# A change to a kernel

A Trainium2 kernel in raw Bass. Each change is traced through the code before it is run; then its result is given, and at the end why.

## The inputs

From the reference program:

~~~python
D_MODEL = 1024
BATCH = 1
SEQ = 128
DEPTH = 1
DEC_BATCH = 1
DEC_SEQ = 1024
PAST_LEN = 128
GRID_W = 64
POOL_GROUPS = 4
POOL_GROUP_DIM = D_MODEL // 8
POOL_DIM = POOL_GROUPS * POOL_GROUP_DIM
POOL_WINDOWS = (2, 4, 8, 16)
DN_HEADS = 8
DN_HEAD_DIM = D_MODEL // DN_HEADS
DN_DIM = DN_HEADS * DN_HEAD_DIM
CONV_K = 5
CHUNK = 64
N_BRANCH = 2
N_EXPERTS = 16
EXPERT_DIM = D_MODEL
EC_FACTOR = 2
EPS = 1e-6
OFF_POOL = 0
OFF_Q = OFF_POOL + POOL_DIM
OFF_K = OFF_Q + DN_DIM
OFF_V = OFF_K + DN_DIM
OFF_G = OFF_V + DN_DIM
OFF_BETA = OFF_G + DN_DIM
OFF_ALPHA = OFF_BETA + 2 * DN_HEADS
OFF_MERGE = OFF_ALPHA + 2 * DN_HEADS
IN_COLS = OFF_MERGE + N_BRANCH * D_MODEL
kernel_name = "hybrid_pool_deltanet_ec_diffusion_step"
_drawn_inputs = setup_inputs
def setup_inputs(seed: int = 0) -> dict:
    key = jax.random.key(seed)
    ks = jax.random.split(key, 26)
    f32 = jnp.float32
    def nrm(k, shape, scale):
        return jax.random.normal(k, shape, f32) * scale
    st_shape = (DEC_BATCH, DEPTH, DN_HEADS, DN_HEAD_DIM, DN_HEAD_DIM)
    a_log = jnp.log(jax.random.uniform(ks[10], (DEPTH, 2, DN_HEADS), f32, 1.0, 16.0))
    dt = jax.random.uniform(ks[11], (DEPTH, 2, DN_HEADS), f32, 1e-3, 1e-1)
    dt_bias = dt + jnp.log(-jnp.expm1(-dt))
    return {
        "x_prompt": nrm(ks[0], (BATCH, SEQ, D_MODEL), 1.0),
        "x_sample": nrm(ks[1], (DEC_BATCH, DEC_SEQ, D_MODEL), 1.0),
        "state_dn_fwd": nrm(ks[2], st_shape, 0.5),
        "state_dn_bwd": nrm(ks[3], st_shape, 0.5),
        "c": nrm(ks[4], (DEC_BATCH, D_MODEL), 1.0),
        "c_ctx": nrm(ks[5], (D_MODEL,), 1.0),
        "ada_w": nrm(ks[6], (DEPTH, D_MODEL, 6 * D_MODEL), 0.02),
        "ada_b": nrm(ks[7], (DEPTH, 6 * D_MODEL), 0.02),
        "norm1_g": 1.0 + nrm(ks[8], (DEPTH, D_MODEL), 0.05),
        "norm2_g": 1.0 + nrm(ks[9], (DEPTH, D_MODEL), 0.05),
        "w_in": nrm(ks[12], (DEPTH, D_MODEL, IN_COLS), D_MODEL ** -0.5),
        "pool_w": nrm(ks[13], (DEPTH, POOL_GROUPS, POOL_GROUP_DIM, POOL_GROUP_DIM), POOL_GROUP_DIM ** -0.5),
        "pool_scale": 1.0 + nrm(ks[14], (DEPTH, POOL_DIM), 0.1),
        "pool_proj": nrm(ks[15], (DEPTH, POOL_DIM, D_MODEL), POOL_DIM ** -0.5),
        "dn_conv": nrm(ks[16], (DEPTH, CONV_K, 3 * DN_DIM), CONV_K ** -0.5),
        "dn_a_log": a_log,
        "dn_dt_bias": dt_bias,
        "dn_onorm_g": 1.0 + nrm(ks[17], (DEPTH, DN_HEAD_DIM), 0.05),
        "dn_proj": nrm(ks[18], (DEPTH, DN_DIM, D_MODEL), DN_DIM ** -0.5),
        "w_out": nrm(ks[19], (DEPTH, D_MODEL, D_MODEL), D_MODEL ** -0.5),
        "router_w": nrm(ks[20], (DEPTH, D_MODEL, N_EXPERTS), D_MODEL ** -0.5),
        "exp_w_gate": nrm(ks[21], (DEPTH, N_EXPERTS, D_MODEL, EXPERT_DIM), D_MODEL ** -0.5),
        "exp_w_up": nrm(ks[22], (DEPTH, N_EXPERTS, D_MODEL, EXPERT_DIM), D_MODEL ** -0.5),
        "exp_w_down": nrm(ks[23], (DEPTH, N_EXPERTS, EXPERT_DIM, D_MODEL), EXPERT_DIM ** -0.5),
        "final_norm_g": 1.0 + nrm(ks[24], (D_MODEL,), 0.05),
    }
def setup_inputs(seed=0):
    import zlib
    import numpy as np
    out = dict(_drawn_inputs(seed))
    spreads = {}
    factors = {'state_dn_fwd': 6.441,
     'state_dn_bwd': 5.19,
     'norm2_g': 3.198,
     'pool_scale': 2.74,
     'dn_onorm_g': 7.294}
    for name, (base, spread) in spreads.items():
        noise = np.random.default_rng([zlib.crc32(name.encode()), seed]).standard_normal(out[name].shape)
        drawn = base * np.exp(spread * noise) if base else spread * noise
        out[name] = jnp.asarray(drawn.astype(out[name].dtype))
    for name, factor in factors.items():
        out[name] = (out[name] * factor).astype(out[name].dtype)
    return out
~~~

## The kernel

This version passes the check below. Parts that the changes do not touch are left out, as marked.

~~~python
from contextlib import ExitStack
import numpy as np
import concourse.bass as bass
from concourse import mybir
ALU = mybir.AluOpType
ACT = mybir.ActivationFunctionType
F32 = mybir.dt.float32
F16 = mybir.dt.float16
U32 = mybir.dt.uint32
AX_X = mybir.AxisListType.X
P = 128
D = 1024
KD = D // P
CTX, LAT = 128, 1024
T = CTX + LAT
NT = T // P
H = 8
# ... lines 18 to 21 left out
TAPS = 5
PAD = TAPS // 2
# ... lines 24 to 39 left out
LEVELS = (2, 4, 8, 16, 32, 64)
SIDE = 2 * KD + NG
SIDE_LOOP = 2 * (H - 1)
PW = CTX + LAT + 4 * PAD
CW = PW - 2 * PAD
LAT0 = CTX + 2 * PAD
LN_EXP = "natural_log_exp_and_others"
# ... lines 47 to 55 left out
def tcol(t):
    return 0 if t == 0 else LAT0 + (t - 1) * P
def build(nc, a, out_p, out_s, out_sf, out_sb, dbg=None, stop=99):
    ctx = ExitStack()
    with ctx:
        sems = {}
        def sem(name):
            if name not in sems:
                sems[name] = ctx.enter_context(nc.semaphore(name))
            return sems[name]
# ... lines 66 to 75 left out
        def take(n):
            o = at_word[0]
            at_word[0] += n
            assert at_word[0] <= WORDS, (at_word[0], WORDS)
            return arena[:, o:o + n]
# ... lines 81 to 89 left out
        ident_h, nident_h = (take(P // 2).bitcast(F16) for _ in range(2))
# ... lines 91 to 101 left out
        tab = {n: take(NT * 2 * H).rearrange("p (t d) -> p t d", t=NT)
# ... lines 103 to 111 left out
        raw = [take(PW) for _ in range(3)]
        qkvg = [take(PW) for _ in range(4)]
        qT, kT, vT, gateT = qkvg
        v3 = lambda x: x.rearrange("p (t c) -> p t c", t=NT)
        half = lambda: v3(take(T // 2).bitcast(F16))
        grow = [take(T) for _ in range(2)]
        dm_flat = [take(T) for _ in range(2)]
        kq_flat = [take(T) for _ in range(2)]
        dm, kq = [v3(x) for x in dm_flat], [v3(x) for x in kq_flat]
        ATTN_AT = at_word[0] - BT_AT
# ... lines 122 to 134 stand in the diff
        HEADS_END_MAX = HEADS_END
        at_word[0] = BT_AT + ATTN_AT
# ... lines 137 to 143 left out
        SET = 2 * D
# ... lines 145 to 179 left out
            sp.dma_start(w_bd, a["w_in"][0].rearrange("(k p) n -> p k n", p=P)[:, :, OFF_BETA:OFF_MERGE]).then_inc(sem("bd_in"), 16)
# ... lines 181 to 410 left out
        TRI = (banks[0:3], banks[3:6])
# ... lines 412 to 422 left out
        def filled(eng, h, d, name, g):
            eng.wait_ge(sem(f"filled{d}"), h * (3 * len(USES[d])) + 3 * use(d, name) + g + 1)
# ... lines 425 to 432 left out
        def all_drained(eng, h, d, name):
            eng.wait_ge(drained_sem(d, name), drained_count(h, d, name, 2))
        def alone(eng):
            eng.sem_inc(sem("waits_kept"), 1)
# ... lines 437 to 464 stand in the diff
                if not (order is FIRST and place <= 2):
                    pe.wait_ge(sem("pj_drained"), place - 2)
            w = w_head[MAT[name[0]]] if name[0] in MAT else w_side["ABCDEF".index(name[0]) % 2]
            ins = nc.tensor.matmul(unit_bank(order, name)[:, 0:n], w[:, k, :], hT3[:, k, at:at + n], start=(k == 0), stop=(k == KD - 1))
            if k == KD - 1:
                ins.then_inc(sem("pj_filled"), 1)
        def projections(pe, h, order):
            for name in order:
                for k in range(KD):
                    project(pe, h, order, name, k)
                    yield
        SPANS_RAW = (PAD, LAT0 + PAD, LAT0 + PAD + 512)
        SPANS_CONV = (0, LAT0, LAT0 + 512)
        def evac_unit(act, h, order, name, place=None):
            span = int(name[1])
            at, n = SPAN[span]
            bank = unit_bank(order, name)
            if place is None:
                place = order.index(name) + 1 if order is FIRST else unit_at(h, name)
            act.wait_ge(sem("pj_filled"), place)
            if name[0] == "g":
                dst = gateT[:, SPANS_CONV[span]:SPANS_CONV[span] + n]
            elif name[0] in MAT:
# ... lines 488 to 494 stand in the diff
        def load_side(sp, tile):
            col = OFF_MERGE + tile * P if not (isinstance(tile, int) and tile >= 2 * KD) else OFF_POOL + (tile - 2 * KD) * P
            par = tile % 2 if isinstance(tile, int) else None
            sp.dma_start(w_side[par], a["w_in"][0].rearrange("(k p) n -> p k n", p=P)[:, :, col:col + P]).then_inc(sem(f"w_side_in{par}"), 16)
        def load_side_loop(sp, h, x):
            sp.dma_start(w_side[x], a["w_in"][0].rearrange("(k p) n -> p k n", p=P)[:, :, bass.ds(OFF_MERGE + (2 * h + x) * P, P)]).then_inc(sem(f"w_side_in{x}"), 16)
        def store_side(sp, h, name, tile, x):
            sp.wait_ge(sem("pj_drained"), unit_at(h, name))
            rows = side_dram[tile * P:(tile + 1) * P, :] if isinstance(tile, int) else side_dram[bass.ds(tile * P, P), :]
            sp.dma_start(rows, side[x]).then_inc(sem(f"side_out{x}"), 16)
        def load_w(sp, h, j):
            off = (OFF_Q, OFF_K, OFF_V, OFF_G)[j]
            sp.dma_start(w_head[j], a["w_in"][0].rearrange("(k p) n -> p k n", p=P)[:, :, bass.ds(off + h * P, P)]).then_inc(sem(f"w_in{j}"), 16)
        def load_decay_and_state(sp, h, what="both"):
            for d in range(2):
                if what != "state":
                    sp.dma_start(grow[d], g_dram[bass.ds(h + d * H, 1), :].to_broadcast([P, T])).then_inc(sem(f"head_in{d}"), 16)
                if what != "decay":
# ... lines 513 to 519 stand in the diff
            sp.dma_start(b_dram[bass.ds(h * P, P), :], kq_flat[1]).then_inc(sem("b_out"), 16)
        def sync4(sp):
            sp.dma_start(small[0:1, 29:32], a["consts"][0][0:1, 0:3]).then_inc(sem("b_out"), 16)
            load_decay_and_state(sp, 0, "decay")
            sp.wait_ge(sem("scan_done"), 1)
            load_decay_and_state(sp, 0, "state")
# ... lines 526 to 545 stand in the diff
            store_side(sp, h, "B2", SIDE_LOOP + 1, 1)
            load_side(sp, SIDE_LOOP + 3)
            sp.wait_ge(sem("conv_done"), 3 * H)
            sp.wait_ge(sem("qd_ready"), 2 * H)
            sp.wait_ge(sem("attn_ready"), 2 * H)
# ... lines 551 to 557 left out
            for d in range(2):
                sp.wait_ge(sem(f"o_drained{d}"), H * NT)
# ... lines 560 to 577 stand in the diff
                    for i in range(3):
                        last = nc.tensor.transpose(TRI[d][g][:, i * P:(i + 1) * P], (kT, vT)[d][:, tcol(3 * g + i):tcol(3 * g + i) + P], ident)
                    last.then_inc(sem(f"filled{d}"), 1)
            for d, name in enumerate(("kk", "kq")):
                if d == 1:
                    pe.wait_ge(sem("q_normed"), h + 1)
                for g in range(3):
                    drained(pe, h, d, name, g)
                    for i in range(3):
# ... lines 587 to 593 stand in the diff
                    drained(pe, h, d, "LT", g)
# ... lines 595 to 600 stand in the diff
                    for i in range(3):
                        last = nc.tensor.transpose(TRI[d][g].bitcast(F16)[:, i * P:(i + 1) * P], src[d][:, 3 * g + i, :], ident_h)
                    last.then_inc(sem(f"filled{d}"), 1)
            def products(d, name, terms):
                for g in range(3):
                    drained(pe, h, d, name, g)
                    for i in range(3):
                        for n, (lhs, rhs) in enumerate(terms):
                            last = nc.tensor.matmul(TRI[d][g][:, i * P:(i + 1) * P], lhs if lhs.shape[1] == P else lhs[:, 3 * g + i, :],
# ... lines 610 to 666 stand in the diff
                    last = nc.tensor.transpose(TRI[0][g][:, i * P:(i + 1) * P], kq[0][:, 3 * g + i, :], ident)
                last.then_inc(sem("filled0"), 1)
# ... lines 669 to 732 stand in the diff
                    src = TRI[d][g] if dt == F32 else TRI[d][g].bitcast(dt)
# ... lines 734 to 786 stand in the diff
                for t in range(NT):
# ... lines 788 to 793 stand in the diff
                for g in range(3):
                    nc.vector.tensor_tensor(Yf[d][:, 3 * g:3 * g + 3, :], kq[0][:, 3 * g:3 * g + 3, :], dm[d][:, 3 * g:3 * g + 3, :], ALU.mult).then_inc(sem("lt_ready"), 1)
            for d in range(2):
                nc.vector.tensor_copy(Xs[d], ident_h.unsqueeze(1).to_broadcast([P, NT, P])).then_inc(sem("X_eye"), 1)
            for d in range(2):
                for g in range(3):
# ... lines 800 to 815 stand in the diff
                    nc.vector.tensor_copy(flat(Zs[1], g), TRI[1][g][:, 0:384]).then_inc(sem("drained1_dve"), 1)
            for lv, b in enumerate(LEVELS):
                copy1(f"Z{b}")
                for d in range(2):
                    for g in range(3):
                        filled(dve, h, d, f"P{b}", g)
# ... lines 822 to 827 stand in the diff
                    filled(dve, h, d, "fix", g)
# ... lines 829 to 849 stand in the diff
            nc.vector.tensor_tensor(kq[0], kq[0], orow.unsqueeze(2).to_broadcast([P, NT, P]), ALU.mult).then_inc(sem("o_normed"), 1)
            on = cols[:, ROW_ONORM:ROW_ONORM + 1]
            b_out = bT3[:, H - 1, :] if last_h else kq_flat[1]
            dve.wait_ge(sem("gate_ready"), h + 1)
            for g in range(3):
                filled(dve, h, 0, "oT", g)
                if g == 0:
                    nc.vector.scalar_tensor_tensor(b_out[:, 0:P], TRI[0][0][:, 0:P], on, gateT[:, 0:P], ALU.mult, ALU.mult)
                    nc.vector.scalar_tensor_tensor(b_out[:, P:3 * P], TRI[0][0][:, P:3 * P], on, gateT[:, LAT0:LAT0 + 2 * P], ALU.mult, ALU.mult).then_inc(sem("drained0_dve"), 1)
                else:
                    at = tcol(3 * g)
# ... lines 861 to 876 stand in the diff
                pool.wait_ge(sem("decay_exp"), 2 * h + d + 1)
                alone(pool)
                nc.gpsimd.affine_select(out=dm[d], in_=dm[d], compare_op=ALU.is_ge, fill=0.0, base=0,
                                        pattern=[[0, NT], [sgn, P]], channel_multiplier=-sgn).then_inc(sem("decay_masked"), 1)
            for d in range(2):
# ... lines 882 to 897 stand in the diff
                pool.wait_ge(sem(f"o_drained{d}"), (h + 1) * NT)
            nc.gpsimd.tensor_tensor(kq[0], kq[0], kq[1], ALU.add).then_inc(sem("o_added"), 1)
            pool.wait_ge(sem("o_added"), h + 1)
            nc.gpsimd.tensor_tensor(kq[1], kq[0], kq[0], ALU.mult).then_inc(sem("o_squared"), 1)
        def prologue_pe(pe):
            units = projections(pe, 0, FIRST)
            def unit():
                for _ in range(KD):
                    next(units)
# ... lines 907 to 929 left out
            unit()
# ... lines 931 to 938 stand in the diff
                    evac_unit(act, 0, FIRST, name)
# ... lines 940 to 954 left out
        def prologue_dve(dve):
# ... lines 956 to 971 left out
            for tap in range(TAPS):
# ... lines 973 to 978 stand in the diff
        @block.sync
# ... lines 980 to 1015 left out
def later(nc, a, v, out_p, out_s, dbg, stop):
    dve_steps = v["dve_steps"]
    alone, reach, at_step = v["alone"], v["reach"], v["at_step"]
    sem, take, at_word, banks, arena = v["sem"], v["take"], v["at_word"], v["banks"], v["arena"]
# ... lines 1020 to 1056 left out
    CH = T // NTC
# ... lines 1058 to 1065 left out
    def sync5(sp):
# ... lines 1067 to 1072 left out
        sp.wait_ge(sem("scan_done"), H + 1)
        for x in range(2):
            sp.wait_ge(sem(f"side_out{x}"), 16 * (H + 3))
# ... lines 1076 to 1082 stand in the diff
            sp.dma_start(u, side_dram[(2 * KD + g) * P:(2 * KD + g + 1) * P, :]).then_inc(sem("pool_src_in"), 16)
            sp.dma_start(inv, a["inv_count"][g:g + 1, :].to_broadcast([P, T])).then_inc(sem("pool_src_in"), 16)
# ... lines 1085 to 1144 left out
        for b, (at, n) in enumerate(COLS):
# ... lines 1146 to 1156 left out
    def dve5(dve):
# ... lines 1158 to 1193 left out
        def means(g):
# ... lines 1195 to 1207 left out
            dve.wait_ge(sem("pool_src_in"), 32 * g + 48)
            step(nc.vector.tensor_tensor(mean, mean, inv, ALU.mult))
# ... lines 1210 to 1216 stand in the diff
        nc.vector.memset(rowbuf[0], 0.0)
        nc.vector.memset(ctxbuf[0], 0.0).then_inc(*reach("halo_zero"))
# ... lines 1219 to 1228 left out
    def dve6(dve):
# ... lines 1230 to 1236 left out
        def mix_sum(n):
            dt, c = (n - MIX_UNITS) // NTC, n % NTC
            dve.wait_ge(sem("mix_prod"), n - MIX_UNITS + 1)
            at = dt * T + c * CH
# ... lines 1241 to 1287 left out
    GROUPS = (range(0, NL2), range(NL2, 2 * NL2), range(2 * NL2, NT))
# ... lines 1289 to 1530 left out
        nc.gpsimd.indirect_dma_start(xs_l, None, xn_dram, bass.IndirectOffsetOnAxis(ap=idx_now[0][:, 0:1], axis=0)).then_inc(sem("xs_in"), 16)
# ... lines 1532 to 1535 left out
        nc.gpsimd.indirect_dma_start(x2_dram, bass.IndirectOffsetOnAxis(ap=idx_now[1][:, 0:1], axis=0), ys_l, None, compute_op=ALU.add).then_inc(sem("scattered"), 16)
        nc.gpsimd.indirect_dma_start(x2_quarters, bass.IndirectOffsetOnAxis(ap=idx_now[1][0:QROWS, 1:2], axis=0), ys_c[0:QROWS, :], None, compute_op=ALU.add).then_inc(sem("scattered"), 16)
# ... lines 1538 to 1666 left out
    def sync10(sp):
# ... lines 1668 to 1671 left out
        for t in range(NT):
            dst = out_p[0] if t == 0 else out_s[0, (t - 1) * P:t * P, :]
            sp.wait_ge(sem("yf_ready"), t + 1)
# ... lines 1675 to 1681 stand in the diff
        for t in range(NT):
            if t in BY_VECTOR:
                act.wait_ge(sem("sq_summed"), BY_VECTOR.index(t) + 1)
# ... lines 1685 to 1755 left out
    for lv in range(7):
# ... lines 1757 to 1780 left out
~~~

## The check

Each version is built for the chip and then run in the instruction-level simulator with its race detector on. The run must end, and the outputs must be finite and agree with the reference within bounds. A version can fail by a data race, a semaphore race, a deadlock, NaN or inf, wrong values, a read of memory that it has not written, or a refusal by the build. The simulator fills memory that was never written with NaN and refuses most reads of bytes that still belong to an earlier tile.

## Change 1, to the kernel above

~~~diff
--- before.py
+++ after.py
@@ -122,13 +122,14 @@
         EARLY = ATTN_AT - 2 * T
         attnT = [v3(take(T)) for _ in range(2)]
         ktok, vtok = v3(take(T)), v3(take(T))
-        vb = [v3(take(T)) for _ in range(2)]
+        vb = [v3(take(T)), vtok]
         Yf = [v3(take(T)) for _ in range(2)]
         nL, nLlo = [half() for _ in range(2)], [half() for _ in range(2)]
         Xs, Ys, Zs = ([half() for _ in range(2)] for _ in range(3))
         S = [[take(P) for _ in range(2)] for _ in range(2)]
         w_side = [take(KD * P).rearrange("p (k n) -> p k n", k=KD) for _ in range(2)]
         side = [take(T) for _ in range(2)]
+        k_next = take(PW)
         scan = dm_flat[0][:, 0:6 * P].rearrange("p (s d c) -> p s d c", s=3, d=2)
         orow = small[:, 8:8 + NT]
         HEADS_END = at_word[0]
@@ -437,28 +438,39 @@
         def tile_at(d, t):
             return t if d == 0 or t == 0 else NT - t
         SPAN = ((0, CTX), (CTX, 512), (CTX + 512, 512))
-        FIRST = ("q0", "q1", "v0", "v1", "k0", "k1", "q2", "v2", "k2", "g0", "g1")
-        ORDER = ("g2", "q0", "q1", "q2", "v0", "A0", "k0", "B0", "A1", "A2", "v1", "v2", "B1", "k1", "B2", "k2", "g0", "g1")
-        ORDER_LAST = ("g2",) + tuple(f"{x}{i}" for x in "ABCDEF" for i in range(3))
+        FIRST = ("q0", "q1", "v0", "v1", "k0", "k1", "q2", "v2", "k2")
+        ORDER = ("q1", "q0", "v0", "k0", "g0", "q2", "A0", "B0", "v1", "v2", "k1", "k2", "g1", "g2", "A1", "A2", "B1", "B2")
+        ORDER_LAST = ("g1", "g0", "A0", "B0", "g2", "A1", "A2", "B1", "B2") + tuple(f"{x}{i}" for x in "CDEF" for i in range(3))
+        FILLS = {"start": 3, "nk": 5, "nq": 12, "kk": 12, "LT": 16, "Y2f": 8, "Y2b": 8, "res": 2, "fix": 4}
+        FILLS |= {f"Z{b}": 3 for b in LEVELS} | {f"P{b}": 3 for b in LEVELS}
+        FILLS |= {f"scan{t}{x}": 1 for t in range(1, NT) for x in "abc"}
+        PLACES = ["start", "nk", "nq", "kk", "LT", "Y2f", "Y2b"] + [f"{x}{b}" for b in LEVELS for x in "ZP"] + ["res", "fix"]
+        PLACES += [f"scan{t}{x}" for t in range(1, NT) for x in "abc"] + ["end"]
+        def units_until(order, place):
+            if place == "end":
+                return len(order)
+            return sum(FILLS[p] for p in PLACES[:PLACES.index(place) + 1]) // KD
+        def units_of(order, place):
+            i = PLACES.index(place)
+            return order[(units_until(order, PLACES[i - 1]) if i else 0):units_until(order, place)]
         UNITS = len(ORDER)
+        UNITS_MAX = len(ORDER_LAST)
         MAT = {"q": 0, "k": 1, "v": 2, "g": 3}
         CONV_TURN = (3, 0, 2, 1)
         def unit_at(h, name):
             return UNITS * h + len(FIRST) + 1 + (ORDER_LAST if isinstance(h, int) and h == H - 1 else ORDER).index(name)
-        def made_at(h, name):
-            if isinstance(h, int) and h == 0:
-                return FIRST.index(name) + 1
-            return UNITS * h + (len(FIRST) + 1 + ORDER.index(name) - UNITS)
         def unit_bank(order, name):
             return banks[6 + ((0 if order is FIRST else len(FIRST)) + order.index(name)) % 2]
+        def tile_units(order, tile):
+            return [n for n in order if n[0] == tile]
         def project(pe, h, order, name, k):
             span = int(name[1])
             at, n = SPAN[span]
             place = order.index(name) + 1 if order is FIRST else unit_at(h, name)
             if k == 0:
-                if span == 0:
+                if name == tile_units(order, name[0])[0]:
                     if name[0] in MAT:
-                        pe.wait_ge(sem(f"w_in{MAT[name[0]]}"), 16 if order is FIRST else 16 * (h + 2))
+                        pe.wait_ge(sem(f"w_in{MAT[name[0]]}"), 16 if order is FIRST else 16 * (h + (1 if name[0] == "g" else 2)))
                     else:
                         x = "ABCDEF".index(name[0])
                         pe.wait_ge(sem(f"w_side_in{x % 2}"), 16 * (h + 1 + x // 2))
@@ -488,7 +500,7 @@
                 dst = raw[MAT[name[0]]][:, SPANS_RAW[span]:SPANS_RAW[span] + n]
             else:
                 x = "ABCDEF".index(name[0])
-                if span == 0:
+                if name == tile_units(order, name[0])[0]:
                     act.wait_ge(sem(f"side_out{x % 2}"), 16 * (h + 1 + x // 2))
                 dst = side[x % 2][:, at:at + n]
             nc.scalar.activation(dst, bank[:, 0:n], ACT.Copy).then_inc(sem("pj_drained"), 1)
@@ -513,7 +525,7 @@
                     sp.dma_start(S[d][1], (a["state_dn_fwd"], a["state_dn_bwd"])[d].rearrange("b l h k v -> (b l h k) v")[bass.ds(h * P, P), :]).then_inc(sem(f"head_in{d}"), 16)
         def store_states(sp, h):
             for d in range(2):
-                sp.wait_ge(sem(f"S_upd{d}"), h * (NT + 1) + 2)
+                sp.wait_ge(sem(f"S_upd{d}"), h * NT + 1)
                 sp.dma_start((out_sf, out_sb)[d].rearrange("b l h k v -> (b l h k) v")[bass.ds(h * P, P), :], S[d][0]).then_inc(sem(f"S_out{d}"), 16)
         def store_b(sp, h):
             sp.wait_ge(sem("b_ready"), h + 1)
@@ -526,20 +538,31 @@
             for x in range(2):
                 load_side(sp, x)
                 sp.sem_inc(sem(f"side_out{x}"), 16)
-            with sp.Fori(0, H - 1) as h:
-                sp.wait_ge(sem("pj_filled"), UNITS * h + FIRST.index("k2") + 1)
-                for j in range(3):
-                    load_w(sp, h + 1, j)
+                sp.sem_inc(sem(f"S_out{x}"), 16)
+            def load_qvk(h):
+                for j in (0, 2, 1):
+                    load_w(sp, h, j)
+            def head(h):
+                if not isinstance(h, int):
+                    sp.wait_ge(sem("pj_filled"), unit_at(h, "k2"))
+                    load_qvk(h + 2)
                 sp.wait_ge(sem("pj_filled"), unit_at(h, "g2"))
                 load_w(sp, h + 1, 3)
+                store_states(sp, h)
                 store_side(sp, h, "A2", 2 * h, 0)
                 load_side_loop(sp, h + 1, 0)
-                store_states(sp, h)
+                for d in range(2):
+                    sp.wait_ge(sem(f"o_drained{d}"), (h + 1) * NT)
+                    sp.wait_ge(sem(f"S_upd{d}"), (h + 1) * NT)
+                load_decay_and_state(sp, h + 1)
                 store_side(sp, h, "B2", 2 * h + 1, 1)
                 load_side_loop(sp, h + 1, 1)
                 store_b(sp, h)
-                sp.wait_ge(sem("scan_done"), h + 2)
-                load_decay_and_state(sp, h + 1)
+            sp.wait_ge(sem("pj_filled"), len(FIRST))
+            load_qvk(1)
+            with sp.Fori(0, H - 2) as h:
+                head(h)
+            head(H - 2)
             h = H - 1
             store_side(sp, h, "A2", SIDE_LOOP, 0)
             load_side(sp, SIDE_LOOP + 2)
@@ -560,18 +583,19 @@
             sp.wait_ge(sem("b_out"), 16 * H)
             sp.dma_start(bT3[:, 0:H - 1, :], b_dram[0:(H - 1) * P, :].rearrange("(k p) t -> p k t", p=P)).then_inc(sem("b_in"), 16)
         def body_pe(pe, h, last_h=False):
-            side_work = projections(pe, h, ORDER_LAST if last_h else ORDER)
-            def fill(n):
-                for _ in range(n):
+            order = ORDER_LAST if last_h else ORDER
+            side_work = projections(pe, h, order)
+            def fill(place):
+                for _ in range(FILLS.get(place, UNITS_MAX * KD)):
                     next(side_work, None)
-            fill(8)
+            fill("start")
             pe.wait_ge(sem("scan_done"), h + 1)
-            for d, name in enumerate(("nq", "nk")):
-                pe.wait_ge(sem("sq_ready"), 2 * h + d + 1)
+            for d, name in ((1, "nk"), (0, "nq")):
+                pe.wait_ge(sem("sq_ready"), 2 * h + 2 - d)
                 for b, (at, n) in enumerate(SPAN):
                     nc.tensor.matmul(TRI[d][b][:, 0:n], ones, dm_flat[d][:, at:at + n], start=True, stop=True).then_inc(sem(f"filled{d}"), 1)
-                fill(8)
-            for d, name in ((1, "vT"), (0, "kT")):
+                fill(name)
+            for d, name in ((0, "kT"), (1, "vT")):
                 pe.wait_ge(sem("k_normed" if d == 0 else "v_ready"), h + 1)
                 for g in range(3):
                     drained(pe, h, d, name, g)
@@ -587,7 +611,7 @@
                         at = tcol(3 * g + i)
                         last = nc.tensor.matmul(TRI[d][g][:, i * P:(i + 1) * P], kT[:, at:at + P], (kT, qT)[d][:, at:at + P], start=True, stop=True)
                     last.then_inc(sem(f"filled{d}"), 1)
-            fill(4)
+            fill("kk")
             for d in range(2):
                 for g in range(3):
                     pe.wait_ge(sem("lt_ready"), 6 * h + 3 * d + g + 1)
@@ -595,6 +619,7 @@
                     for i in range(3):
                         last = nc.tensor.transpose(TRI[d][g][:, i * P:(i + 1) * P], Yf[d][:, 3 * g + i, :], ident)
                     last.then_inc(sem(f"filled{d}"), 1)
+            fill("LT")
             def turn(d, name, src):
                 for g in range(3):
                     drained(pe, h, d, name, g)
@@ -610,57 +635,66 @@
                                                     rhs if rhs.shape[1] == P else rhs[:, 3 * g + i, :],
                                                     start=(n == 0), stop=(n == len(terms) - 1))
                     last.then_inc(sem(f"filled{d}"), 1)
-            fill(24 if last_h else 46)
             for d in range(2):
                 pe.wait_ge(sem("X_init"), 6 * h + 3 * d + 3)
                 turn(d, "Y2", Xs)
-                if d == 0:
-                    fill(3)
+                fill(("Y2f", "Y2b")[d])
             for lv, b in enumerate(LEVELS):
                 for d in range(2):
                     products(d, f"Z{b}", [(nL[d], Ys[d])])
-                fill(3)
+                fill(f"Z{b}")
                 for d in range(2):
                     products(d, f"P{b}", [(Xs[d], Zs[d])])
-                fill(2)
+                fill(f"P{b}")
                 for d in range(2):
                     turn(d, f"X{b}", Ys)
             for d in range(2):
                 pe.wait_ge(sem("nLlo_ready"), 2 * h + d + 1)
-                products(d, "res", [(nL[d], Ys[d]), (nLlo[d], Ys[d]), (nident_h, Ys[d]), (ident_h, ident_h)])
+                products(d, "res", [(nL[d], Ys[d]), (nLlo[d], Ys[d]), (ident_h, ident_h)])
+            fill("res")
             for d in range(2):
                 products(d, "fix", [(Xs[d], Zs[d])])
-            for d in range(2):
-                all_drained(pe, h, d, "fix")
-                pe.wait_ge(sem("qd_ready"), 2 * h + d + 1)
-                pe.wait_ge(sem("attn_ready"), 2 * h + d + 1)
-            fill(3)
-            n_fills = 30 if last_h else 14
-            scan_fills = [(t, i) for t in range(NT) for i in range(3)]
-            scan_fills = [scan_fills[j * len(scan_fills) // n_fills] for j in range(n_fills)]
-            for t in range(NT):
+            fill("fix")
+            def predict(t):
                 for d in range(2):
-                    s, ti = S[d][min(t, 1)], tile_at(d, t)
-                    at = tcol(ti)
-                    pe.wait_ge(sem(f"S_upd{d}"), h * (NT + 1) + t + 1)
                     if t == 1:
                         pe.wait_ge(sem(f"head_in{d}"), 32 * h + 32)
-                    nc.tensor.matmul(TRI[d][0][:, 0:P], kT[:, at:at + P], s, start=True, stop=True).then_inc(sem(f"kS_filled{d}"), 1)
-                fill(scan_fills.count((t, 0)))
+                        all_drained(pe, h, d, "fix")
+                    else:
+                        pe.wait_ge(sem(f"S_upd{d}"), h * NT + t)
+                    at = tcol(tile_at(d, t))
+                    nc.tensor.matmul(TRI[d][0][:, 0:P], kT[:, at:at + P], S[d][1], start=True, stop=True).then_inc(sem(f"kS_filled{d}"), 1)
+            def correct(t):
                 for d in range(2):
-                    pe.wait_ge(sem(f"R_ready{d}"), h * NT + t + 1)
-                    nc.tensor.matmul(TRI[d][1][:, 0:P], Yf[d][:, tile_at(d, t), :], scan[:, 0, d, :], start=True, stop=True).then_inc(sem(f"vn_filled{d}"), 1)
-                fill(scan_fills.count((t, 1)))
+                    if t == 0:
+                        pe.wait_ge(sem("vb_ready"), 2 * h + d + 1)
+                    else:
+                        pe.wait_ge(sem(f"R_ready{d}"), h * (NT - 1) + t)
+                    nc.tensor.matmul(TRI[d][1][:, 0:P], Yf[d][:, tile_at(d, t), :], vb[d][:, 0, :] if t == 0 else scan[:, 0, d, :], start=True, stop=True).then_inc(sem(f"vn_filled{d}"), 1)
+            def advance(t):
                 for d in range(2):
-                    s, ti = S[d][min(t, 1)], tile_at(d, t)
+                    ti = tile_at(d, t)
                     pe.wait_ge(sem(f"vn_ready{d}"), h * NT + t + 1)
-                    nc.tensor.matmul(TRI[d][0][:, 0:P], ktok[:, ti, :], scan[:, 2, d, :], start=True, stop=True)
+                    nc.tensor.matmul(TRI[d][0][:, P:2 * P] if t == 0 else TRI[d][0][:, 0:P], ktok[:, ti, :], scan[:, 2, d, :], start=True, stop=True)
                     if t > 0:
                         pe.wait_ge(sem(f"o_drained{d}"), h * NT + t)
-                    nc.tensor.matmul(TRI[d][2][:, 0:P], grow[d][:, ti * P:(ti + 1) * P], s, start=True, stop=False)
-                    nc.tensor.matmul(TRI[d][2][:, 0:P], attnT[d][:, ti, :], scan[:, 1, d, :], start=False, stop=True).then_inc(sem(f"o_filled{d}"), 1)
-                fill(scan_fills.count((t, 2)))
-            fill(UNITS * KD)
+                        pe.wait_ge(sem("qd_ready"), 2 * h + d + 1)
+                        nc.tensor.matmul(TRI[d][2][:, 0:P], grow[d][:, ti * P:(ti + 1) * P], S[d][1], start=True, stop=False)
+                    pe.wait_ge(sem("attn_ready"), 2 * h + d + 1)
+                    nc.tensor.matmul(TRI[d][2][:, 0:P], attnT[d][:, ti, :], scan[:, 1, d, :], start=(t == 0), stop=True).then_inc(sem(f"o_filled{d}"), 1)
+            predict(1)
+            correct(0)
+            fill("scan1a")
+            advance(0)
+            for t in range(1, NT):
+                if t > 1:
+                    predict(t)
+                    fill(f"scan{t}a")
+                correct(t)
+                fill(f"scan{t}b")
+                advance(t)
+                fill(f"scan{t}c")
+            fill("end")
             pe.wait_ge(sem("o_normed"), h + 1)
             for g in range(3):
                 for i in range(3):
@@ -669,64 +703,54 @@
         def flat(x, g):
             return x[:, 3 * g:3 * g + 3, :].rearrange("p t c -> p (t c)")
         def body_act(act, h, last_h=False):
-            def evac(*names):
-                for name in names:
-                    evac_unit(act, h, ORDER_LAST if last_h else ORDER, name)
+            order = ORDER_LAST if last_h else ORDER
+            def evac(place):
+                for name in units_of(order, place):
+                    evac_unit(act, h, order, name)
             def silu(j):
-                if j < 3:
-                    act.wait_ge(sem("conv_done"), 3 * h + CONV_TURN.index(j))
-                else:
-                    act.wait_ge(sem("pj_drained"), unit_at(h, "g2"))
+                act.wait_ge(sem("conv_done"), 3 * h + CONV_TURN.index(j))
+                alone(act)
                 for n, at in ((CTX, 0), (LAT, LAT0)):
-                    last = nc.scalar.activation(qkvg[j][:, at:at + n], qkvg[j][:, at:at + n], ACT.Silu)
+                    last = nc.scalar.activation(qkvg[j][:, at:at + n], (k_next if j == 1 else qkvg[j])[:, at:at + n], ACT.Silu)
                 if j == 2:
                     last.then_inc(sem("v_ready"), 1)
-                elif j == 3:
-                    last.then_inc(sem("gate_ready"), 1)
                 else:
                     last.then_inc(sem("qk_silu"), 1)
-                    act.wait_ge(sem("qk_silu"), 2 * h + j + 1)
+                    act.wait_ge(sem("qk_silu"), 2 * h + 2 - j)
                     nc.scalar.activation(dm_flat[j][:, 0:CTX], qkvg[j][:, 0:CTX], ACT.Square)
                     nc.scalar.activation(dm_flat[j][:, CTX:T], qkvg[j][:, LAT0:LAT0 + LAT], ACT.Square).then_inc(sem("sq_ready"), 1)
+            silu(1)
             silu(0)
             silu(2)
+            act.preload_act_table_set(LN_EXP)
             act.wait_ge(sem("scan_done"), h + 1)
-            for name in ("g0", "g1"):
-                evac_unit(act, h, ORDER, name, made_at(h, name))
-            silu(1)
-            evac("g2")
-            silu(3)
-            evac("A0" if last_h else "q0")
-            act.preload_act_table_set(LN_EXP)
-            for d in range(2):
+            evac("start")
+            for d in (1, 0):
                 for b, (at, n) in enumerate(SPAN):
                     filled(act, h, d, ("nq", "nk")[d], b)
                     nc.scalar.activation(dm_flat[d][:, at:at + n], TRI[d][b][:, 0:n], ACT.Ln, bias=eps_c).then_inc(sem(f"drained{d}_act"), 1)
-            for d in (1, 0):
                 all_drained(act, h, d, ("nq", "nk")[d])
                 nc.scalar.activation(dm_flat[d], dm_flat[d], ACT.Exp, scale=-0.5, bias=qscale_c if d == 0 else 0.0).then_inc(sem("rnorm"), 1)
-            evac("A1" if last_h else "q1")
+                evac(("nq", "nk")[d])
             for g in range(3):
                 filled(act, h, 0, "kT", g)
                 nc.scalar.activation(flat(ktok, g), TRI[0][g][:, 0:384], ACT.Copy).then_inc(sem("drained0_act"), 1)
+            for d in range(2):
+                act.wait_ge(sem("gdiff"), 2 * h + d + 1)
+                nc.scalar.activation(dm_flat[d], dm_flat[d], ACT.Exp).then_inc(sem("decay_exp"), 1)
             act.wait_ge(sem("b_out"), 16 * h + 16)
             for d in range(2):
                 for g in range(3):
                     filled(act, h, d, ("kk", "kq")[d], g)
                     nc.scalar.activation(kq_flat[d][:, g * 384:(g + 1) * 384], TRI[d][g][:, 0:384], ACT.Copy).then_inc(sem(f"drained{d}_act"), 1)
-            for d in range(2):
-                act.wait_ge(sem("gdiff"), 2 * h + d + 1)
-                nc.scalar.activation(dm_flat[d], dm_flat[d], ACT.Exp).then_inc(sem("decay_exp"), 1)
+            evac("kk")
             for d in range(2):
                 nc.scalar.activation(grow[d], grow[d], ACT.Exp).then_inc(sem("grow_exp"), 1)
             for d in range(2):
                 for g in range(3):
                     act.wait_ge(sem("nl_masked"), 6 * h + 3 * d + g + 1)
                     nc.scalar.activation(flat(nL[d], g), flat(Yf[d], g), ACT.Copy).then_inc(sem("nL_ready"), 1)
-            if last_h:
-                evac("A2", "B0", "B1")
-            else:
-                evac("q2", "v0", "A0", "k0", "B0", "A1")
+            evac("LT")
             def copy(d, name, dst, dt=F32):
                 for g in range(3):
                     filled(act, h, d, name, g)
@@ -734,53 +758,64 @@
                     nc.scalar.activation(flat(dst[d], g), src[:, 0:384], ACT.Copy).then_inc(sem(f"drained{d}_act"), 1)
             for d in range(2):
                 copy(d, "Y2", Ys, F16)
-            for lv, b in enumerate(LEVELS):
+                evac(("Y2f", "Y2b")[d])
+            for b in LEVELS:
                 copy(0, f"Z{b}", Zs)
+                evac(f"Z{b}")
+                evac(f"P{b}")
                 for d in range(2):
                     copy(d, f"X{b}", Xs, F16)
-                done = (("B2",), ("C0",), ("C1",), (), ("C2",), ()) if last_h else (("A2",), (), ("v1",), ("v2",), (), ("B1",))
-                evac(*done[lv])
             copy(0, "res", Zs)
-            done_scan = {0: ("D0",), 2: ("D1",), 5: ("D2",), 7: ("E0",)} if last_h else {1: ("k1",), 6: ("B2",)}
-            for t in range(NT):
+            evac("res")
+            evac("fix")
+            def new_values(t):
                 for d in range(2):
                     ti = tile_at(d, t)
                     act.wait_ge(sem(f"vn_filled{d}"), h * NT + t + 1)
                     nc.scalar.activation(scan[:, 2, d, :], TRI[d][1][:, 0:P], ACT.Copy, scale=tab["kd"][:, ti, bass.ds(h + d * H, 1)])
                     nc.scalar.activation(scan[:, 1, d, :], TRI[d][1][:, 0:P], ACT.Copy).then_inc(sem(f"vn_ready{d}"), 1)
+            def outputs(t):
                 for d in range(2):
                     act.wait_ge(sem(f"o_filled{d}"), h * NT + t + 1)
                     nc.scalar.activation(kq[d][:, tile_at(d, t), :], TRI[d][2][:, 0:P], ACT.Copy).then_inc(sem(f"o_drained{d}"), 1)
-                evac(*done_scan.get(t, ()))
-            if last_h:
-                evac("E1", "E2", "F0", "F1", "F2")
-            else:
-                evac("k2")
+            new_values(0)
+            evac("scan1a")
+            outputs(0)
+            for t in range(1, NT):
+                if t > 1:
+                    evac(f"scan{t}a")
+                new_values(t)
+                evac(f"scan{t}b")
+                outputs(t)
+                evac(f"scan{t}c")
+            evac("end")
             act.wait_ge(sem("o_sumsq"), h + 1)
             nc.scalar.activation(orow, orow, ACT.Ln, scale=1.0 / P, bias=eps_c).then_inc(sem("o_ln"), 1)
             act.wait_ge(sem("o_ln"), h + 1)
             nc.scalar.activation(orow, orow, ACT.Exp, scale=-0.5).then_inc(sem("o_rstd"), 1)
+            act.wait_ge(sem("pj_drained"), unit_at(h, "g2"))
+            alone(act)
+            for n, at in ((CTX, 0), (LAT, LAT0)):
+                last = nc.scalar.activation(gateT[:, at:at + n], gateT[:, at:at + n], ACT.Silu)
+            last.then_inc(sem("gate_ready"), 1)
+        conv_to = (qT, k_next, vT)
         def conv_tap(dve, h, j, tap):
             if tap == 0:
-                dve.wait_ge(sem("pj_drained"), made_at(h, ("q2", "k2", "v2")[j]))
+                name = ("q2", "k2", "v2")[j]
+                dve.wait_ge(sem("pj_drained"), FIRST.index(name) + 1 if isinstance(h, int) and h == 0 else unit_at(h - 1, name))
             else:
                 dve.wait_ge(sem("tap_done"), h * (3 * (TAPS - 1)) + (CONV_TURN.index(j) - 1) * (TAPS - 1) + tap)
             w = conv_w[:, bass.ds(tap * 3 * H + j * H + h, 1)]
             if tap == 0:
-                ins = nc.vector.tensor_scalar(qkvg[j][:, 0:CW], raw[j][:, 0:CW], w, None, ALU.mult)
+                ins = nc.vector.tensor_scalar(conv_to[j][:, 0:CW], raw[j][:, 0:CW], w, None, ALU.mult)
             else:
-                ins = nc.vector.scalar_tensor_tensor(qkvg[j][:, 0:CW], raw[j][:, tap:tap + CW], w, qkvg[j][:, 0:CW], ALU.mult, ALU.add)
+                ins = nc.vector.scalar_tensor_tensor(conv_to[j][:, 0:CW], raw[j][:, tap:tap + CW], w, conv_to[j][:, 0:CW], ALU.mult, ALU.add)
             ins.then_inc(sem("tap_done" if tap < TAPS - 1 else "conv_done"), 1)
         def body_dve(dve, h, last_h=False):
-            for tap in range(TAPS):
-                conv_tap(dve, h, 1, tap)
             for d, name in ((1, "k_normed"), (0, "q_normed")):
                 dve.wait_ge(sem("rnorm"), 2 * h + 2 - d)
                 nc.vector.tensor_tensor(qkvg[d][:, 0:CTX], qkvg[d][:, 0:CTX], dm_flat[d][:, 0:CTX], ALU.mult)
                 nc.vector.tensor_tensor(qkvg[d][:, LAT0:LAT0 + LAT], qkvg[d][:, LAT0:LAT0 + LAT], dm_flat[d][:, CTX:T], ALU.mult).then_inc(sem(name), 1)
-            for g in range(3):
-                filled(dve, h, 1, "vT", g)
-                nc.vector.tensor_copy(flat(vtok, g), TRI[1][g][:, 0:384]).then_inc(sem("drained1_dve"), 1)
             for d in range(2):
                 dve.wait_ge(sem(f"head_in{d}"), 32 * h + 32)
                 dve.wait_ge(sem("q_normed" if d == 0 else "k_normed"), h + 1)
@@ -788,6 +823,9 @@
                     last = nc.vector.tensor_scalar(dm_flat[d][:, t * P:(t + 1) * P], grow[d][:, t * P:(t + 1) * P],
                                                    tab["gc"][:, t, bass.ds(h + d * H, 1)], 0.0, ALU.subtract, ALU.min)
                 last.then_inc(sem("gdiff"), 1)
+            for g in range(3):
+                filled(dve, h, 1, "vT", g)
+                nc.vector.tensor_copy(flat(vtok, g), TRI[1][g][:, 0:384]).then_inc(sem("drained1_dve"), 1)
             for d in range(2):
                 dve.wait_ge(sem("decay_masked"), 2 * h + d + 1)
                 all_drained(dve, h, 0, "kk")
@@ -800,16 +838,16 @@
                     filled(dve, h, d, "LT", g)
                     nc.vector.tensor_tensor(Yf[d][:, 3 * g:3 * g + 3, :], TRI[d][g][:, 0:384].rearrange("p (t c) -> p t c", t=3),
                                             tab["nbeta"][:, 3 * g:3 * g + 3, bass.ds(h + d * H, 1)].to_broadcast([P, 3, P]), ALU.mult).then_inc(sem(f"drained{d}_dve"), 1)
-            for d in range(2):
-                dve.wait_ge(sem("grow_exp"), 2 * h + d + 1)
-                nc.vector.tensor_tensor(grow[d][:, 0:CTX], qT[:, 0:CTX], grow[d][:, 0:CTX], ALU.mult)
-                nc.vector.tensor_tensor(grow[d][:, CTX:T], qT[:, LAT0:LAT0 + LAT], grow[d][:, CTX:T], ALU.mult).then_inc(sem("qd_ready"), 1)
             dve.wait_ge(sem("X_eye"), 2 * h + 2)
             for d in range(2):
                 for g in range(3):
                     dve.wait_ge(sem("nL_ready"), 6 * h + 3 * d + g + 1)
                     alone(dve)
                     nc.vector.copy_predicated(Xs[d][:, 3 * g:3 * g + 3, :], masks[:, d, 0, :].unsqueeze(1).to_broadcast([P, 3, P]), nL[d][:, 3 * g:3 * g + 3, :]).then_inc(sem("X_init"), 1)
+            for d in range(2):
+                dve.wait_ge(sem("grow_exp"), 2 * h + d + 1)
+                nc.vector.tensor_tensor(grow[d][:, 0:CTX], qT[:, 0:CTX], grow[d][:, 0:CTX], ALU.mult)
+                nc.vector.tensor_tensor(grow[d][:, CTX:T], qT[:, LAT0:LAT0 + LAT], grow[d][:, CTX:T], ALU.mult).then_inc(sem("qd_ready"), 1)
             def copy1(name):
                 for g in range(3):
                     filled(dve, h, 1, name, g)
@@ -822,6 +860,11 @@
                         alone(dve)
                         nc.vector.copy_predicated(Ys[d][:, 3 * g:3 * g + 3, :], masks[:, 1 - d, lv + 1, :].unsqueeze(1).to_broadcast([P, 3, P]),
                                                   TRI[d][g][:, 0:384].rearrange("p (t c) -> p t c", t=3)).then_inc(sem(f"drained{d}_dve"), 1)
+                if lv == 0:
+                    all_drained(dve, h, 1, "kq")
+                    dve.wait_ge(sem("qd_ready"), 2 * h + 2)
+                if not last_h and lv < TAPS:
+                    conv_tap(dve, h + 1, 0, lv)
             copy1("res")
             for d in range(2):
                 for g in range(3):
@@ -829,21 +872,36 @@
                     nc.vector.tensor_tensor(flat(Yf[d], g), TRI[d][g][:, 0:384], flat(Ys[d], g), ALU.add).then_inc(sem(f"drained{d}_dve"), 1)
             for d in range(2):
                 dve.wait_ge(sem("vb_ready"), 2 * h + d + 1)
-            for t in range(NT):
+            def remainder(t):
                 for d in range(2):
                     ti = tile_at(d, t)
-                    dve.wait_ge(sem(f"kS_filled{d}"), h * NT + t + 1)
+                    dve.wait_ge(sem(f"kS_filled{d}"), h * (NT - 1) + t)
                     nc.vector.scalar_tensor_tensor(scan[:, 0, d, :], TRI[d][0][:, 0:P], tab["nbeg"][:, ti, bass.ds(h + d * H, 1)],
                                                    vb[d][:, ti, :], ALU.mult, ALU.add).then_inc(sem(f"R_ready{d}"), 1)
-                if not last_h:
-                    conv_tap(dve, h + 1, 2 * (t // TAPS), t % TAPS)
+            def state(t):
                 for d in range(2):
                     ti = tile_at(d, t)
-                    s = S[d][min(t, 1)]
                     dve.wait_ge(sem(f"o_filled{d}"), h * NT + t + 1)
-                    nc.vector.scalar_tensor_tensor(s, s, tab["dl"][:, ti, bass.ds(h + d * H, 1)], TRI[d][0][:, 0:P], ALU.mult, ALU.add).then_inc(sem(f"S_upd{d}"), 1)
+                    if t == 0:
+                        dve.wait_ge(sem(f"S_out{d}"), 16 * h + 16)
+                        nc.vector.tensor_copy(S[d][0], TRI[d][0][:, P:2 * P]).then_inc(sem(f"S_upd{d}"), 1)
+                    else:
+                        nc.vector.scalar_tensor_tensor(S[d][1], S[d][1], tab["dl"][:, ti, bass.ds(h + d * H, 1)], TRI[d][0][:, 0:P], ALU.mult, ALU.add).then_inc(sem(f"S_upd{d}"), 1)
+            taps = [(j, tap) for j in (2, 1) for tap in range(TAPS)]
+            def tap():
+                if not last_h:
+                    conv_tap(dve, h + 1, *taps.pop(0))
+            remainder(1)
+            tap()
+            state(0)
+            tap()
+            state(1)
+            for t in range(2, NT):
+                remainder(t)
+                tap()
+                state(t)
             if not last_h:
-                conv_tap(dve, h + 1, 2, TAPS - 1)
+                conv_tap(dve, h + 1, 1, TAPS - 1)
             dve.wait_ge(sem("o_squared"), h + 1)
             nc.vector.tensor_reduce(orow, kq[1], AX_X, ALU.add).then_inc(sem("o_sumsq"), 1)
             dve.wait_ge(sem("o_rstd"), h + 1)
@@ -861,16 +919,10 @@
                     nc.vector.scalar_tensor_tensor(b_out[:, 3 * g * P:(3 * g + 3) * P], TRI[0][g][:, 0:3 * P], on, gateT[:, at:at + 3 * P], ALU.mult, ALU.mult).then_inc(sem("drained0_dve"), 1)
             nc.vector.memset(small[:, 5:6], 0.0).then_inc(sem("b_ready"), 1)
             nc.vector.memset(small[:, 3:4], 0.0).then_inc(sem("scan_done"), 1)
-            for d in range(2):
-                dve.wait_ge(sem(f"S_out{d}"), 16 * h + 16)
-                nc.vector.memset(S[d][0], 0.0).then_inc(sem(f"S_upd{d}"), 1)
         def dve4_first(dve):
             dve.wait_ge(sem("mod_saved"), 16 * (NCG // 2))
             dve.wait_ge(sem("g_saved"), 16)
             nc.vector.memset(small[:, 3:4], 0.0).then_inc(sem("scan_done"), 1)
-            dve.wait_ge(sem("scan_done"), 1)
-            for d in range(2):
-                nc.vector.memset(S[d][0], 0.0).then_inc(sem(f"S_upd{d}"), 1)
         def body_pool(pool, h):
             for d in range(2):
                 sgn = 1 - 2 * d
@@ -882,16 +934,19 @@
                 for g in range(3):
                     pool.wait_ge(drained_sem(d, "LT"), drained_count(h, d, "LT", g))
                     alone(pool)
-                    nc.gpsimd.affine_select(out=Yf[d][:, 3 * g:3 * g + 3, :], in_=Yf[d][:, 3 * g:3 * g + 3, :], compare_op=ALU.not_equal, fill=0.0, base=0,
+                    nc.gpsimd.affine_select(out=Yf[d][:, 3 * g:3 * g + 3, :], in_=Yf[d][:, 3 * g:3 * g + 3, :], compare_op=ALU.not_equal, fill=-1.0, base=0,
                                             pattern=[[0, 3], [-1, P]], channel_multiplier=1).then_inc(sem("nl_masked"), 1)
             for d in range(2):
+                all_drained(pool, h, 1, f"P{LEVELS[d]}")
+                pool.wait_ge(sem("nL_ready"), 6 * h + 3 * d + 3)
+                nc.gpsimd.tensor_tensor(nLlo[d], Yf[d], nL[d], ALU.subtract).then_inc(sem("nLlo_ready"), 1)
+            for d in range(2):
+                all_drained(pool, h, 1, f"P{LEVELS[2 + d]}")
                 pool.wait_ge(sem("decay_masked"), 2 * h + d + 1)
                 all_drained(pool, h, 1, "kq")
                 nc.gpsimd.tensor_tensor(attnT[d], kq[1], dm[d], ALU.mult).then_inc(sem("attn_ready"), 1)
             for d in range(2):
-                pool.wait_ge(sem("nL_ready"), 6 * h + 3 * d + 3)
-                nc.gpsimd.tensor_tensor(nLlo[d], Yf[d], nL[d], ALU.subtract).then_inc(sem("nLlo_ready"), 1)
-            for d in range(2):
+                all_drained(pool, h, 1, f"P{LEVELS[4 + d]}")
                 all_drained(pool, h, 1, "vT")
                 nc.gpsimd.tensor_tensor(vb[d], vtok, tab["beta"][:, :, bass.ds(h + d * H, 1)].to_broadcast([P, NT, P]), ALU.mult).then_inc(sem("vb_ready"), 1)
             for d in range(2):
@@ -931,8 +986,6 @@
             pe_decay_rows(pe)
             ada_set(pe, 2, range(3, 8))
             pe_gate2(pe)
-            unit()
-            unit()
         def prologue_act(act):
             def evacs(*names):
                 for name in names:
@@ -973,6 +1026,8 @@
                 conv_tap(dve, 0, 2, tap)
             dve_part(dve, 2)
             dve_gate2(dve)
+            for tap in range(TAPS):
+                conv_tap(dve, 0, 1, tap)
             dve4_first(dve)
         RES = dict(locals())
         from_later = later(nc, a, RES, out_p, out_s, dbg, stop)
@@ -1076,7 +1131,7 @@
         sp.dma_start(u, side_dram[2 * KD * P:(2 * KD + 1) * P, :]).then_inc(sem("pool_src_in"), 16)
         sp.dma_start(inv, a["inv_count"][0:1, :].to_broadcast([P, T])).then_inc(sem("pool_src_in"), 16)
         for d in range(2):
-            sp.wait_ge(sem(f"S_out{d}"), 16 * H)
+            sp.wait_ge(sem(f"S_out{d}"), 16 * (H + 1))
         sp.dma_start(pool_w, a["pool_w"][0].rearrange("g c n -> c g n")).then_inc(sem("pool_src_in"), 16)
         for g in range(1, NG):
             sp.wait_ge(sem("pool_in_ready"), g)
@@ -1210,7 +1265,7 @@
             nc.vector.tensor_tensor(mean, mean, u, ALU.subtract).then_inc(sem("pool_in_ready"), 1)
         dve.wait_ge(sem("scan_done"), H + 1)
         for d in range(2):
-            dve.wait_ge(sem(f"S_out{d}"), 16 * H)
+            dve.wait_ge(sem(f"S_out{d}"), 16 * (H + 1))
         for x in range(2):
             dve.wait_ge(sem(f"side_out{x}"), 16 * (H + 3))
         nc.vector.memset(colbuf[0], 0.0)
@@ -1675,7 +1730,7 @@
             sp.dma_start(dst, xf[t]).then_inc(sem("y_out"), 16)
         sp.wait_ge(sem("y_out"), 16 * NT)
         for d in range(2):
-            sp.wait_ge(sem(f"S_out{d}"), 16 * H)
+            sp.wait_ge(sem(f"S_out{d}"), 16 * (H + 1))
     def act10(act):
         act.preload_act_table_set(LN_EXP)
         n = ACT_PRO + 2 * NT
~~~

### Trace

1. Hunks in order.
- Buffers: `vb[1]` becomes `vtok`; `k_next` (PW words) is added.
- Tables: FIRST, ORDER, ORDER_LAST, FILLS, PLACES; `made_at` goes; the w_in and side_out waits key on a tile's first unit; g waits 16*(h+1).
- SP: S_out preset 16, `load_qvk`, earlier decay/state loads, S_upd counts of NT per head.
- PE: nk before nq, kT before vT, fills by place, `nident_h` dropped, scan split into predict/correct/advance, with tile 0 using TRI[d][0] columns P:2P.
- ACT: silu order, gate silu last, evac by place.
- DVE: k conv into `k_next`, q taps between levels, remainder/state split, memsets of S removed.
- Pool: diagonal fill -1.0, nLlo/attn/vb reordered.
- Prologue: two units fewer, k taps added. Later: S_out waits 16*(H+1).

2. Unit numbering. FIRST has 9 units, places 1..9; `unit_at(0,"q1")` = 0+9+1+0 = 10. UNITS = 18, so head 1 starts at 28. Bank parity is (9+index)%2; 18 is even, so it alternates across heads. PE drops two `unit()` calls, 11 to 9, which matches.

3. Fill positions: start 3, nk 8, nq 20, kk 32, LT 48, Y2f 56, Y2b 64, levels to 100, res 102, fix 106, scan 130, then end. Could PE block on `pj_drained >= place-2` for a unit ACT evacuates only later? Unit 2 starts inside nq (position 16) and needs unit 0, evacuated at nk. Unit 3 starts at 24 in kk and needs unit 1, evacuated at nq. Unit 5 starts at 40 in LT and needs unit 3, evacuated at kk. In the last head 86 matmuls remain at end, and ACT reaches `evac("end")` without needing them. No cycle.

4. Weights. Projecting q in head h needs w_in0 at 16(h+2). Head 0 needs 32: the prologue load plus `load_qvk(1)` after pj_filled 9. The loop for h=0..5 loads heads 2..7, each after k2, and ORDER puts all q and v units before k2. Head 6 needs 128 = 8 loads, which exist. g waits 16(h+1), with `load_w(h+1, 3)` after g2. These close.

5. Conv. Turns are q 1, v 2, k 3. `silu(1)` waits 3h+3, covering all. q tap 0 for h+1 overwrites qT after P1, guarded by `all_drained(dve, h, 1, "kq")` for PE's reads and `qd_ready` for DVE's own. q2 is index 5, complete at position 48 and evacuated at LT. v and k use 10 taps: two early `tap()` calls, seven in t=2..8, one explicit. `k_next` of head h+1 is written long after head h's silu(1), since DVE waits rnorm. raw is refilled only after ACT's `scan_done` wait.

6. silu(1) and its squares now write kT and dm_flat[1] before the scan_done wait. Head h's last readers of kT are PE predictions; ACT has passed outputs(8) and o_sumsq by then. `scan` inside dm_flat[0] is likewise finished. sq_ready is 2h+1 for k and 2h+2 for q, matching PE's `2*h + 2 - d`.

7. vtok as vb[1]: Pool writes vb[0] from vtok first, then scales vtok in place element for element. Its readers, PE correct(0) and DVE remainder, wait for vb_ready. The next DVE write of vtok waits vT of the next head, issued after them on PE. Closed.

8. Diagonal -1: nL now carries -I. Each Z gains -Y; P gains -XᵀY, which stays inside the finished blocks, while the level mask selects only the newly joined blocks. X_init's mask must already exclude the diagonal, since identity survived it with nL's zero diagonal. In res, nLᵀY already contains -Y, so dropping `(nident_h, Ys[d])` is exact. nLlo's diagonal is -1 - (-1) = 0.

9. State counts. S_upd gets 9 per head; predict(2) waits h*9+2, which covers state(0) and state(1). kS_filled and R_ready get 8 per head, and the waits use `h*(NT-1)+t`. S_out: preset 16, and DVE at h waits 16h+16, i.e. store h-1. The end is 16*9. SP reloads S[d][1] and grow after o_drained and S_upd at 9(h+1). Values are sound: with a zero initial state, tile 0 needs only Yf, vb, attnT, ktok and the `kd` scale.

10. PSUM banks in the scan. PE issues predict(1): `TRI[d][0][:, 0:P]`, then kS_filled. DVE remainder(1) waits kS_filled and reads `TRI[d][0][:, 0:P]`. PE continues with correct(0), gated by vb_ready, then advance(0): `pe.wait_ge(sem(f"vn_ready{d}"), h * NT + t + 1)` followed by a matmul into `TRI[d][0][:, P:2 * P]`. What orders that write after DVE's read of the same bank? vn_ready for t=0 comes from ACT new_values(0), gated by vn_filled from correct(0). R_ready is absent: correct(0) takes its `if t == 0` branch with vb_ready. So DVE's read of columns 0:P and PE's write of P:2P share bank 0 of TRI[d], all quadrants, with no ordering edge. In the old code R_ready preceded the update matmul on every t.

11. Do the two accesses touch the same bytes? No, the columns are disjoint. Does that save it? The Trainium skill's PSUM page says two engines on one bank and quadrant collide even at disjoint columns, with wrong reads and a hardware error. Disjointness therefore does not close it.

12. Second pair. DVE runs remainder(1), tap, then state(0), reading `TRI[d][0][:, P:2 * P]`. PE needs R_ready (already given by remainder(1)) for correct(1), then vn_ready of t=1 and advance(1) writes `TRI[d][0][:, 0:P]`. ACT's path to that vn_ready is outputs(0), new_values(1); none waits for S_upd. The tap of about 1156 elements lasts most of a microsecond, near the time ACT needs for its activations, so a real overlap is plausible. PE's first wait on S_upd in a head is in predict(2), and it comes after advance(1). The same-bank pair is unordered again, in every head.

13. Other banks: correct(1) on bank 1 follows vn_ready(0). Bank 2 in advance(1) follows o_drained. Those stay ordered.

14. Space: one T (1152 words) is given back and PW (1160) taken, growth of 8 words. The prologue's k taps write `k_next`, and S and w_side move; whether prologue buffers reach those words lies in left-out lines.

15. Weighing: counters, weights and algebra hold. The fault met first is the unordered bank sharing of TRI[d][0] between PE's tile-0 state matmul and DVE's remainder(1), then between state(0) and advance(1). The bytes never overlap, so values would survive a byte-level view; the remaining doubt is whether the detector judges by bank. The forecast is a data race by PSUM bank conflict, in the first head's scan.

Verdict before the run: it fails with a data race (chance of passing: 42 in 100).

### Result

The version failed with a data race.

~~~text
PsumBankConflict: PSUM bank conflict (core 0): PE WRITE(bank0) and the earlier DVE READ(bank0) both use PSUM bank 0, partitions 0-31, and nothing orders them: the earlier instruction is DVE instruction #208 and engine PE is only synchronized with DVE instructions through #207.
Prior Instruction I-7235 : DVE TensorScalarPtr out=[dt.float32@arena_set+28117:[[53157, 128], [1, 128]]] in=[dt.float32@bank0_set:[[512, 128], [1, 128]], dt.float32@arena_set:R[DVE_tmp_7240][[53157, 128], [1, 1]], dt.float32@arena_set+37461:[[53157, 128], [1, 128]]] op0=AluOpType.mult reverse0=False op1=AluOpType.add reverse1=False apply_transpose=False is_tensor_scalar_addr=False is_scalar_tensor_tensor=True is_tensor_tensor_scan=False negate_second_output=False  update:S[R_ready0]++1
Current Instruction I-2032 :  PE Matmult wait:S[vn_ready0]>=R[PE_tmp_2029] out=[dt.float32@bank0_set+128:[[512, 128], [1, 128]]] in=[dt.float32@arena_set+28629:[[53157, 128], [1, 128]], dt.float32@arena_set+35029:[[53157, 128], [1, 128]]] start_tensor_calc=True stop_tensor_calc=True tile_size=(128, 128) tile_position=(0, 0) 
~~~

## Trying a fix

Step 10 found this: PE Matmult I-2032, holding only `vn_ready0`, writes `bank0_set+128` against DVE #208, the `R_ready0` read in `remainder(1)`. PE needs `R_ready{d}` before `advance(0)` and, for step 12's pair, tile 0's `S_upd{d}` before `advance(1)`, for both d.

~~~diff
--- before.py
+++ after.py
@@ -675,4 +675,8 @@
                 for d in range(2):
                     ti = tile_at(d, t)
+                    if t == 0:
+                        pe.wait_ge(sem(f"R_ready{d}"), h * (NT - 1) + 1)
+                    elif t == 1:
+                        pe.wait_ge(sem(f"S_upd{d}"), h * NT + 1)
                     pe.wait_ge(sem(f"vn_ready{d}"), h * NT + t + 1)
                     nc.tensor.matmul(TRI[d][0][:, P:2 * P] if t == 0 else TRI[d][0][:, 0:P], ktok[:, ti, :], scan[:, 2, d, :], start=True, stop=True)
~~~

Each write to `TRI[d][0]` now follows the DVE read before it. `remainder(1)` needs only `predict(1)` and `vb_ready`; `state(0)` needs `advance(0)` and the previous head's store, so neither wait closes a cycle. Counts match 8 `R_ready` and 9 `S_upd` increments per head. The remaining doubt is a later fault hidden by this stop, likely in left-out tail loads or buffers that share the moved words. Chance of passing: 77 in 100.

The patched version passed the check.

The run confirms that both edges satisfy the detector in all eight heads, without a cycle; the patched version was not run on a chip. The patch cures the fault, giving up `advance(0)` running beside `remainder(1)` and `advance(1)` beside `state(0)`. "`state(0)` needs `advance(0)` and the previous head's store" is incomplete: outside the last head, the preceding `tap()` waits for `v2`, evacuated at P8. The left-out-line doubt was a guess.

## Why change 1 failed

The Trainium skill's PSUM page decides the case: a TensorE write and a VectorE read on one bank and quadrant collide even at disjoint columns, raising an error and mostly corrupting the read. Before the change, the matmul into `TRI[d][1]` waited on `R_ready{d}` in every tile, ahead of the update matmul; `correct(0)` waits on `vb_ready` instead.

On a chip the failing version would be exposed whenever the two accesses overlap in time; it was not run there.

The trace in hindsight. The forecast was right. Step 10 decided it, finding the reported pair and the missing `R_ready`; step 11 rightly refused disjoint columns as a defence. Step 12's second pair, which the message does not report, is real by the code, and the patched version orders it with the `S_upd` wait.

Step 8's "X_init's mask must already exclude the diagonal" rested on unprinted masks. Step 14 rested on left-out lines for the prologue. The result settles step 15's doubt: the detector judges by bank. The patched version's pass supports the conclusions of steps 3 to 9 in the simulator only.

Step 3 is false in one number: `ORDER_LAST` has 21 units, so 168 matmuls, of which 130 are placed before the end; 38 remain there, not 86. Its conclusion does not rest on that number. Step 5 misnames a place: `LEVELS` begins at 2, so the first q tap follows P2, and there is no P1.

To carry over. When a change drops a semaphore wait, reorders accesses or moves a PSUM result to other columns of a shared bank, check that every two accesses by different engines to one bank and quadrant, reads included, are still ordered.
